# A change to a kernel

A Trainium2 kernel in raw Bass. Each change is traced through the code before it is run; then its result is given, and at the end why.

## The inputs

From the reference program:

~~~python
D_MODEL = 1024
BATCH = 1
SEQ = 256
DEPTH = 2
DEC_BATCH = 8
DEC_SEQ = 4
PAST_LEN = 2048
PAGE_SIZE = 128
N_A_LAYERS = (DEPTH + 1) // 2
N_C_LAYERS = DEPTH // 2
HA_HEADS = 4
HA_DK = 128
HA_DV = 128
HA_FDIM = HA_HEADS * HA_DK
HA_WIDTH = HA_HEADS * HA_DV
SC_WIDTH = D_MODEL - HA_WIDTH
SC_KERNEL = 3
EVEN_IN = 2 * HA_FDIM + 2 * HA_WIDTH + 3 * SC_WIDTH
EVEN_SPLITS = (HA_FDIM, 2 * HA_FDIM, 2 * HA_FDIM + HA_WIDTH, 2 * HA_FDIM + 2 * HA_WIDTH,
               2 * HA_FDIM + 2 * HA_WIDTH + SC_WIDTH, 2 * HA_FDIM + 2 * HA_WIDTH + 2 * SC_WIDTH)
GLA_HEADS = 4
GLA_KEY = D_MODEL // 2
GLA_VAL = D_MODEL
GLA_DK = GLA_KEY // GLA_HEADS
GLA_DV = GLA_VAL // GLA_HEADS
GLA_RANK = 16
GLA_NORMALIZER = 16.0
ODD_IN = 2 * GLA_KEY + 2 * GLA_VAL + GLA_RANK
ODD_SPLITS = (GLA_KEY, 2 * GLA_KEY, 2 * GLA_KEY + GLA_VAL, 2 * GLA_KEY + 2 * GLA_VAL)
MEM_LEN = 256
MEM_HEADS = 4
MEM_HD = D_MODEL // MEM_HEADS
N_GROUPS = 4
EXP_PER_GROUP = 8
TOP_K = 2
D_EXPERT = 512
~~~

The reference program's inputs, by name, type and shape:

~~~text
x_prompt: float32 [1, 256, 1024]
x_sample: float32 [8, 4, 1024]
state_hgrn: float32 [1, 8, 4, 128, 128]
state_conv: float32 [1, 8, 2, 512]
state_gla: float32 [1, 8, 4, 128, 256]
cache_mem_k: float32 [2, 8, 256, 4, 256]
cache_mem_v: float32 [2, 8, 256, 4, 256]
mem_prompt: float32 [1, 256, 1024]
w_in_a: float32 [1, 1024, 3584]
lb_a: float32 [1, 512]
conv_w: float32 [1, 512, 3]
gnorm_a: float32 [1, 128]
w_out_a: float32 [1, 1024, 1024]
w_in_c: float32 [1, 1024, 3088]
w_gk2: float32 [1, 16, 512]
b_gk2: float32 [1, 512]
gnorm_c: float32 [1, 256]
w_out_c: float32 [1, 1024, 1024]
w_mq: float32 [2, 1024, 1024]
w_mk: float32 [2, 1024, 1024]
w_mv: float32 [2, 1024, 1024]
w_mo: float32 [2, 1024, 1024]
ln_g: float32 [2, 3, 1024]
ln_b: float32 [2, 3, 1024]
w_grp: float32 [2, 1024, 4]
b_grp: float32 [2, 4]
w_er: float32 [2, 4, 1024, 8]
b_er: float32 [2, 4, 8]
w_gate: float32 [2, 4, 8, 1024, 512]
w_up: float32 [2, 4, 8, 1024, 512]
w_down: float32 [2, 4, 8, 512, 1024]
~~~

## The kernel

This version passes the check below. Parts that the changes do not touch are left out, as marked.

~~~python
from contextlib import ExitStack
import concourse.bass as bass
from concourse import mybir
ALU = mybir.AluOpType
ACT = mybir.ActivationFunctionType
AX = mybir.AxisListType
F32 = mybir.dt.float32
I32 = mybir.dt.int32
P = 128
# ... lines 10 to 15 stand in the diff
        self.eng, self.own, self.base, self.n, self.told = eng, own, base, 0, {}
    def step(self, ins):
        self.n += 1
        ins.then_inc(self.own, 1)
        self.eng.wait_ge(self.own, self.base + self.n)
    def tell(self, ins, sem, base=0):
        self.told[sem.name] = self.told.get(sem.name, 0) + 1
        ins.then_inc(sem, 1)
        self.eng.wait_ge(sem, base + self.told[sem.name])
def build(nc, I, O):
    _, SEQ, D = I["x_prompt"].shape
    DB, DS, _ = I["x_sample"].shape
    NA, _, HEADS, DK, HDV = I["state_hgrn"].shape
    NC_, GDV = I["state_gla"].shape[0], I["state_gla"].shape[4]
    DEPTH, _, MEM, MH, MHD = I["cache_mem_k"].shape
    GROUPS, EPG, DE = I["b_er"].shape[1], I["b_er"].shape[2], 512
    CW = I["conv_w"].shape[1]
    NE = GROUPS * EPG
    KC = D // P
    NS = DB * DS
    NT = SEQ + NS
    PT_ = SEQ // P
    ROWS = [P] * PT_ + [NS]
    TT = len(ROWS)
    ORDER = [PT_] + list(range(PT_))
    HALF = 512
    SLOTS = 4
# ... lines 43 to 46 left out
    UNITS = 12
# ... lines 48 to 50 left out
    QUAD = 32
    NEAR = 6
    SL = 3
    MT_ = MEM // P
    RANK = I["w_gk2"].shape[1]
    ALPHA = (2.0 * DEPTH) ** 0.25
    LN_EPS, RMS_EPS = 1e-5, 1e-6
    assert NA == 1 and NC_ == 1 and DEPTH == 2 and PT_ == 2 and DK == P and DS == 4 and D == 1024
    DVC = [HDV // P, GDV // P]
    def cols(t):
        return slice(t * P, t * P + ROWS[t])
    ctx = ExitStack()
    with ctx:
        sems = {}
        def S(name):
            if name not in sems:
                sems[name] = ctx.enter_context(nc.semaphore(name))
# ... lines 68 to 84 stand in the diff
        XT = sb("XT", [P, KC, NT])
        GB = sb("GB", [P, 2, D])
        convw = sb("convw", [P, CW // P, 3])
        gnorm = [sb(f"gnorm{l}", [P, DVC[l]]) for l in range(2)]
        wgz = sb("wgz", [P, KC, RANK])
        wgk2 = sb("wgk2", [RANK, HEADS * DK])
        bgk2 = sb("bgk2", [P, HEADS])
        gz = sb("gz", [RANK, NT])
        router_w = sb("router_w", [P, KC, GROUPS + NE])
# ... lines 94 to 102 stand in the diff
        ps = ctx.enter_context(nc.psum_tensor("ps", [P, 8, HALF], F32))
        class Region:
            def __init__(self):
                self.at = 0
# ... lines 107 to 118 left out
        memT = MEMB[:, 0, 0:KC * MEM].rearrange("p (k m) -> p k m", k=KC)
        MK = MEMB[:, 0, KC * MEM:].rearrange("p (i d) -> p i d", i=MT_)
        VP = MEMB[:, 1, 0:MT_ * D].rearrange("p (i d) -> p i d", i=MT_)
# ... lines 122 to 125 left out
        MIX = []
        for l in range(2):
            r, nv = Region(), DVC[l] * P
            m = dict(q=r.take(HEADS, NT), k=r.take(HEADS, NT), b=r.take(HEADS, NT),
                     g=r.take(HEADS * DVC[l], NT), v=r.take(TT, HEADS * nv),
                     qkd=r.take(2 * NT), kexp_all=r.take(DB * P),
                     o=mixed, ktok=r.take(TT, P), sq=r.take(DVC[l], NT), rs=r.take(NT),
                     s1=r.take(nv), sf=r.take(nv), dec=[r.take(DB + PT_), small[:, :, :].rearrange("p a b -> p (a b)")[:, 0:DB + PT_]],
                     s0=r.take(DB, nv), near=r.take(NEAR, QUAD), diag=r.take(QUAD), st=r.take(TT, P), kd1=r.take(NT))
            m["qd"] = m["qkd"][:, 0:NT]
            m["conv_rows"] = m["qkd"][:, 0:CW]
            m["kexp"] = m["kexp_all"][0:NS, :].rearrange("p (b d) -> p b d", b=DB)
            spare = GB[:, :, :].rearrange("p a d -> p (a d)")
            m["qk"] = [x[:, 0:(LEVELS - 1) * NT].rearrange("p (v t) -> p v t", v=LEVELS - 1) for x in (spare, shared)]
            m["kd"] = [m["qkd"][:, NT:2 * NT], m["kd1"]]
            m["tmp"] = m["o"][:, 0:HEADS, :]
            m["so"] = m["sq"].rearrange("p c t -> p (c t)")[:, 0:2 * nv].rearrange("p (r v) -> p r v", r=2)
            if l == 0:
                m["conv"] = [r.take(CW // P, NT) for _ in range(3)]
                m["up"], m["us"] = r.take(CW // P, SEQ + 2), r.take(CW // P, DB, 6)
                conv_tok = r.take(CW, rows=2 + 2 * DB)
                conv_tail = r.take(CW // P, 2 + 2 * DB)
            assert r.at <= O_AT
            MIX.append(m)
        def halves(x, lv, upto):
            v = x[:, 0:upto].rearrange("p (n two h) -> p n two h", two=2, h=(1 << lv) // 2)
            return v[:, :, 0, :], v[:, :, 1, :]
        conv_in = MIX[0]["conv_rows"][0:2 * DB, :]
        r = Region()
        QT = r.take(KC, NT)
        KV = [r.take(MT_, D) for _ in range(3)]
        KT = [r.take(KC, MEM) for _ in range(2)]
        PR = r.take(MH, MEM)
        PRT = r.take(MT_, MH * P)
        SS, SST = r.take(MEM), r.take(MT_, P)
# ... lines 161 to 177 left out
        units = []
# ... lines 179 to 200 left out
            return ring_slot(l, n % RING).rearrange("p (j k n) -> p j k n", j=GANG, k=per)
        def wslot(l, name):
            return W[:, UNIT[l, name] % SLOTS, :].rearrange("p (k n) -> p k n", k=KC)
# ... lines 204 to 210 stand in the diff
        jobs = {}
        order = []
        def plan(stage, *names):
            jobs.setdefault(stage, [])
            for name in names:
                jobs[stage].append((len(order), name))
# ... lines 217 to 223 stand in the diff
                if name[0] != "v":
                    plan(stage, *[("feat", name, c) for c in range(4)])
                else:
# ... lines 227 to 233 stand in the diff
            plan(("fill", l), ("memtok", "mv0", 0), ("memtok", "mv0", 1), ("memtok", "mv1", 0))
            plan(("fill", l), *[("kt", "kt", j) for j in range(4)])
            plan(("xt", 1 + 3 * l), *[("xt", t, h) for t in (PT_, 0) for h in range(2)])
            plan(("fill", l), ("memtok", "mv1", 1))
# ... lines 238 to 242 left out
        def number(stage, name=None):
            return max(n for n, j in jobs[stage] if name is None or j[1] == name) + 1
        def part(stage, after=None, upto=None):
            lo = number(stage, after) if after else 0
            hi = number(stage, upto) if upto else number(stage)
            return [j for j in jobs[stage] if lo <= j[0] < hi]
        BETWEEN = [
            {(0, 1): 2, (0, 2): 1, (0, 3): 2, (0, 4): 1, (1, 1): 2, (1, 2): 1, (1, 3): 2, (1, 4): 1,
             (2, 1): 5, (2, 2): 1, (2, 3): 1, (2, 4): 1, (3, 1): 2, (3, 2): 1, (3, 3): 1, (3, 4): 4, (4, 0): 1},
            {(0, 1): 1, (0, 2): 1, (0, 3): 5, (0, 4): 1, (1, 1): 1, (1, 3): 1,
             (2, 1): 1, (2, 3): 1, (3, 1): 1, (3, 3): 1, (3, 4): 4, (4, 0): 1},
        ]
        def between(l, h, place):
            lo = sum(n for at, n in BETWEEN[l].items() if at < (h, place))
            return jobs["fill", l][lo:lo + BETWEEN[l].get((h, place), 0)]
        def done_in_head(l, n):
            name = units[n][1]
# ... lines 260 to 266 left out
        per_layer = dict(
# ... lines 268 to 270 left out
            rms=HEADS, state_new=HEADS, state_out=32 * HEADS, early_out=16 * HEADS, kt_full=4 * DB, kt_a=2 * DB, kt_d=2 * DB, ssc=DB, ssel=DB, osel=DB, os_ps=1, smax=1, sexp=1, sp_ready=1, spt_ps=1, spt_sb=1, psc=PT_,
            pmax=PT_, pexp=PT_, pr_ready=PT_, prt_ps=PT_, prt_sb=PT_, po_ps=PT_, oa_ready=TT, pv_done=DB,
            memk_out=16, logits=TT, assigned=1, ranks=1, counts=1, rounds_known=1, gdiff=1, gexp=1)
# ... lines 274 to 287 stand in the diff
                    i = 2 * l + (name[:2] == "mo")
                    sp.wait_ge(S("mix_unit"), 2 * i + int(name[-1]) + 1)
                else:
                    stage = [s for s in (("in", l), ("fill", l), ("mq", l)) if name in [j[1][1] for j in jobs[s]]][0]
                    sp.wait_ge(S("pipe_full"), number(stage, name))
            n = 0
            rm1 = None
            for l in range(DEPTH):
# ... lines 296 to 300 left out
                def load_dense(n):
                    sp.dma_start(W[:, n % SLOTS, :], I["dense"][DENSE.index(units[n])]).then_inc(S(f"w_in{n % SLOTS}"), 16)
                def ring_done(r):
                    sp.wait_ge(S(f"unit_done{l - 1}"), rm1 * (GANGS * UNITS) + (GANGS * UNITS - RING + r + 1))
# ... lines 305 to 315 stand in the diff
                early, late, s0 = slice(0, DB // 2), slice(DB // 2, DB), MIX[l]["s0"]
                n = start + SLOTS
                for h in range(HEADS):
                    while done_in_head(l, n - SLOTS) <= h:
# ... lines 320 to 322 left out
                    sp.wait_ge(S("state_half"), count_at("state_half", l, h + 1))
                    sp.dma_start(s_out[h][:, early], s0[:, early]).then_inc(S("early_out"), 16)
                    sp.wait_ge(S("state_new"), count_at("state_new", l, h + 1))
                    sp.dma_start(s_out[h][:, late], s0[:, late]).then_inc(S("state_out"), 16)
                    sp.dma_start(p_out[h], MIX[l]["sf"]).then_inc(S("state_out"), 16)
                    sp.wait_ge(S("early_out"), count_at("early_out", l, 16 * (h + 1)))
                    if h + 1 < HEADS:
                        sp.dma_start(s0[:, early], s_in[h + 1][:, early]).then_inc(S(f"s0_in{l}"), 16)
                    sp.wait_ge(S("state_out"), count_at("state_out", l, 32 * (h + 1)))
                    if h + 1 < HEADS:
                        sp.dma_start(s0[:, late], s_in[h + 1][:, late]).then_inc(S(f"s0_in{l}"), 16)
                def load_unit(n, gang):
                    rows = expert_rows[n % UNITS]
                    sp.dma_start(ring_slot(l, n % RING).unsqueeze(1), rows[:, bass.ds(gang + l * GANGS, 1), :]).then_inc(S(f"ring{n % RING}_in{l}"), 16)
                caches = [I[name][l, b].rearrange("(i p) h d -> p i (h d)", p=P) for name in ("cache_mem_k", "cache_mem_v") for b in range(DB)]
                for i in range(2 * DB):
                    if i == 0:
                        sp.wait_ge(S("rms"), count_at("rms", l, HEADS))
# ... lines 341 to 347 left out
                    elif i == 3:
                        sp.wait_ge(S("mix_unit"), 2 * (2 * l) + 2)
                        if l == 0:
                            sp.wait_ge(S("stores"), 32)
                    elif i < DB + 4:
                        sp.wait_ge(S("kt_full"), count_at("kt_full", l, 4 * (i - 3)))
                    elif i < DB + 6:
                        sp.wait_ge(S("ssc"), count_at("ssc", l, i - 5))
                    else:
                        sp.wait_ge(S("pv_done"), count_at("pv_done", l, i - 6 - DB + 1))
                    sp.dma_start(KV[HOMES[i]], caches[i]).then_inc(S(f"kv_in{HOMES[i]}"), 16)
                for r in range(RING):
                    if ring_units[r]:
                        used(UNIT[l, ring_units[r]])
                    elif not ring_units[:r].count(None):
                        sp.wait_ge(S("memk_out"), 16 * (l + 1))
                        sp.wait_ge(S("memv_out"), 16 * (l + 1))
                        sp.wait_ge(S("oa_ready"), count_at("oa_ready", l, TT))
                    load_unit(r, 0)
                sp.wait_ge(S("rounds_known"), count_at("rounds_known", l, 1))
                rm1 = sp.value_load(rounds[0:1, 0:1], min_val=0, max_val=ROUNDS - 1)
                with sp.Fori(0, rm1 * (GANGS // 2) + (GANGS // 2 - 1)) as ii:
                    for n in range(2 * UNITS):
                        sp.wait_ge(S(f"unit_done{l}"), ii * (2 * UNITS) + (n + 1))
                        load_unit(n + RING, (ii * 2 + (n + RING) // UNITS) % GANGS)
                for n in range(2 * UNITS - RING):
                    sp.wait_ge(S(f"unit_done{l}"), rm1 * (GANGS * UNITS) + ((GANGS - 2) * UNITS + n + 1))
                    load_unit(n + RING, GANGS - 2 + (n + RING) // UNITS)
        @block.gpsimd
# ... lines 377 to 417 stand in the diff
            for l in range(2):
                load(gnorm[l][:], I[("gnorm_a", "gnorm_c")[l]][0].rearrange("(c p) -> p c", p=P), "small_in")
# ... lines 420 to 425 stand in the diff
                def exponents(h):
                    b, qk, kd, dec = m["b"][:, h, :], m["qk"][h % 2], m["kd"][h % 2], m["dec"][h % 2]
                    pool.wait_ge(S("b_ready"), count_at("b_ready", l, h + 1))
# ... lines 429 to 453 left out
                if l == 0:
                    pool.wait_ge(S("pipe_free"), number(("fill", l), "ct"))
                    pool.dma_start(O["conv_p"][0, 0], conv_tok[0:2, :]).then_inc(S("stores"), 16)
                    pool.dma_start(O["conv_s"][0].rearrange("b j w -> (b j) w"), conv_tok[2:2 + 2 * DB, :]).then_inc(S("stores"), 16)
                pool.wait_ge(S("pipe_free"), number(("fill", l), "mk1"))
# ... lines 459 to 463 left out
                pool.wait_ge(S("pipe_free"), number(("fill", l)))
                pool.dma_start(O["mem_v"][l, 0].rearrange("(i p) h d -> p i (h d)", p=P), VP).then_inc(S("memv_out"), 16)
# ... lines 466 to 470 left out
            for n, t in enumerate(ORDER):
                pool.wait_ge(S("ln_done"), 3 * (LNS - 1) + n + 1)
                dst = O["y_prompt"][0, t * P:(t + 1) * P, :] if t < PT_ else O["y_sample"].rearrange("b t d -> (b t) d")
                pool.dma_start(dst, X[0:ROWS[t], t, :]).then_inc(S("stores"), 16)
# ... lines 475 to 478 left out
        def _(pe):
            mm, tr = pe.matmul, pe.transpose
# ... lines 481 to 483 left out
            def run_jobs(stage, some=None):
                for n, (kind, name, c) in jobs[stage] if some is None else some:
                    if n >= 2:
                        pe.wait_ge(S("pipe_free"), n - 1)
                    bank = ps[:, 6 + n % 2, :]
# ... lines 489 to 508 stand in the diff
                            last = mm(bank[0:RANK, 0:NT], wgz[:, k, :], XT[:, k, :], start=(k == 0), stop=(k == KC - 1))
                    elif kind == "gk":
                        if c == 0:
                            pe.wait_ge(S("pipe_free"), number(("in", 1), "gz"))
                        last = mm(bank[:, 0:NT], wgk2[:, c * P:(c + 1) * P], gz[:], start=True, stop=True)
                    elif kind == "tok":
# ... lines 515 to 517 left out
                        for k in range(KC):
                            if c < PT_:
                                last = mm(bank[:, :], XT[:, k, cols(c)], w[:, k, :], start=(k == 0), stop=(k == KC - 1))
                                continue
# ... lines 522 to 538 stand in the diff
                    elif kind == "ct":
                        pe.wait_ge(S("conv_u"), 1)
                        for k in range(CW // P):
                            last = tr(bank[0:2 + 2 * DB, k * P:(k + 1) * P], conv_tail[:, k, :], ident)
                    elif kind == "kt":
                        if c == 0:
                            pe.wait_ge(S("pipe_free"), number(stage, "mk1"))
# ... lines 546 to 549 left out
                if stage[0] != "fill" and (some is None or some and some[-1][0] + 1 == number(stage)):
                    pe.wait_ge(S("pipe_free"), number(stage))
# ... lines 552 to 568 left out
            def mixer(l):
# ... lines 570 to 573 left out
                for h in range(HEADS):
# ... lines 575 to 582 left out
                    for t in range(PT_):
                        at = lambda a, n: slice(t * P + a, t * P + a + n)
# ... lines 585 to 603 left out
                    if l and h == HEADS // 2:
                        pe.wait_ge(S("pipe_free"), number(("fill", l), "v1"))
# ... lines 606 to 728 left out
            def logits(l, t):
                stage = ("xt", 2 + 3 * l)
                xt = [j for j in jobs[stage] if j[1][1] == t]
# ... lines 732 to 736 left out
                for k in range(KC):
                    if k % 4 == 0:
                        pe.wait_ge(S("pipe_free"), xt[k // 4][0] + 1)
# ... lines 740 to 742 left out
            def moe(l):
# ... lines 744 to 821 left out
                            for u in range(4):
                                unit(odd * UNITS + 8 + u, turn, HT, [4, 5])
                pe.wait_ge(S(f"y_sb{l}"), rm1 * GANGS + (GANGS + 1))
# ... lines 825 to 841 stand in the diff
                run_jobs(("xt", 1 + 3 * l), by_tile[:4])
                run_jobs(("fill", l), between(l, HEADS, 0))
                run_jobs(("xt", 1 + 3 * l), by_tile[4:])
# ... lines 845 to 852 left out
        def _(act):
            st = Steps(act, S("act_step"))
            fn = act.activation
            def load_gb(inst):
# ... lines 857 to 859 left out
                act.dma_start(GB[:, 0, :], I["ln_g"][l, n].partition_broadcast(P)).then_inc(S("gb_in"), 16)
                act.dma_start(GB[:, 1, :], I["ln_b"][l, n].partition_broadcast(P)).then_inc(S("gb_in"), 16)
            def empty_jobs(stage, some=None):
                for n, (kind, name, c) in jobs[stage] if some is None else some:
                    act.wait_ge(S("pipe_full"), n + 1)
                    bank = ps[:, 6 + n % 2, :]
                    l = stage[1]
                    m = MIX[l] if l < 2 else None
                    full = bank[:, 0:NT]
                    if kind == "xt":
                        src = bank.rearrange("p (k t) -> p k t", k=4)[:, :, 0:ROWS[name]]
                        ins = fn(XT[:, 4 * c:4 * c + 4, cols(name)], src, ACT.Copy)
                    elif kind == "feat" and name[:2] == "mq":
                        ins = fn(QT[:, 4 * int(name[2]) + c, :], full, ACT.Copy, scale=float(MHD) ** -0.5)
                    elif kind == "feat" and name in ("bg", "cg", "h"):
                        ins = fn(m["conv"][("bg", "cg", "h").index(name)][:, c, :], full, ACT.Copy)
                    elif kind == "feat" and name == "f":
                        ins = fn(m["b"][:, c, :], full, ACT.Copy)
                    elif kind == "feat" and name == "q" and l == 0:
                        ins = fn(m["q"][:, c, :], full, ACT.Silu)
                    elif kind == "feat" and name == "q":
                        ins = fn(m["q"][:, c, :], full, ACT.Copy, scale=float(DK) ** -0.5)
                    elif kind == "feat" and name == "k":
                        ins = fn(m["k"][:, c, :], full, ACT.Copy)
                    elif kind == "feat":
                        ins = fn(m["g"][:, 4 * (name == "g1") + c, :], full, ACT.Silu)
                    elif kind == "gz":
                        ins = fn(gz[:], bank[0:RANK, 0:NT], ACT.Copy)
                    elif kind == "gk":
                        ins = fn(m["b"][:, c, :], full, ACT.Identity, bias=bgk2[:, c:c + 1])
                    elif kind == "tok":
                        at = HALF * (name == "v1")
                        if c < PT_:
                            ins = fn(m["v"][:, c, at:at + HALF], bank, ACT.Copy)
# ... lines 894 to 901 stand in the diff
                        ins = fn(dst[:, c, at:at + HALF], bank, ACT.Copy)
                    elif kind == "ct":
                        ins = fn(conv_tok, bank[0:2 + 2 * DB, :], ACT.Copy)
                    elif kind == "kt":
                        ins = fn(KTP[:, 2 * c:2 * c + 2, :].rearrange("p c m -> p (c m)"), bank, ACT.Copy)
                    ins.then_inc(S("pipe_free"), 1)
            def mixer(l):
                m, dvc = MIX[l], DVC[l]
                z, tmp = m["b"], m["tmp"]
                stage = ("in", l)
                empty_jobs(stage, part(stage, upto=GATES[l]))
                act.wait_ge(S("pipe_free"), number(stage, GATES[l]))
# ... lines 914 to 963 left out
            def norm(inst, tiles=range(TT)):
                if inst % 3 == 0:
                    act.preload_act_table_set(EXP_AND_LN)
                for n in tiles:
                    R = ROWS[ORDER[n]]
# ... lines 969 to 1021 left out
            def moe(l):
# ... lines 1023 to 1027 left out
                def move_gathered(it):
                    act.wait_ge(S(f"xg_ps0{l}"), it + 1)
                    fn(XG[:, 0:4, :].rearrange("p k c -> p (k c)"), ps[:, 0, :], ACT.Copy).then_inc(S(f"xg_a{l}"), 1)
                move_gathered(0)
                with act.Fori(0, rm1 + 1) as rd:
                    with act.Fori(0, GANGS) as p:
# ... lines 1034 to 1039 left out
                        act.wait_ge(S(f"ht_ps{l}"), it + 1)
                        fn(HT.rearrange("p f c -> p (f c)"), ps[:, 2, :], ACT.Copy).then_inc(S(f"ht{l}"), 1)
                        act.wait_ge(S(f"pwt_ps{l}"), it + 2)
# ... lines 1043 to 1049 stand in the diff
                norm(1 + 3 * l, (0, 1))
                empty_jobs(("xt", 1 + 3 * l), by_tile[:4])
                norm(1 + 3 * l, (2,))
                empty_jobs(("fill", l), between(l, HEADS, 0))
                empty_jobs(("xt", 1 + 3 * l), by_tile[4:])
                attention(l)
                by_tile = jobs["xt", 2 + 3 * l]
                norm(2 + 3 * l, (0, 1))
                empty_jobs(("xt", 2 + 3 * l), by_tile[:4])
                norm(2 + 3 * l, (2,))
                empty_jobs(("xt", 2 + 3 * l), by_tile[4:])
# ... lines 1061 to 1066 left out
        def _(dve):
            st = Steps(dve, S("dve_step"))
            step, tell = st.step, st.tell
            tt, ts, stt, cp, red = (dve.tensor_tensor, dve.tensor_scalar, dve.scalar_tensor_tensor,
                                    dve.tensor_copy, dve.tensor_reduce)
            def bc(ap, *shape):
                return ap.to_broadcast(list(shape))
            def conv_head(m):
                dve.memset(m["up"][:, :, 0:2], 0.0)
                dve.wait_ge(S("conv_ps"), 1)
                for c in range(CW // P):
                    ins = cp(m["us"][:, c, :, 0:2], ps[:, 0, c * 16:(c + 1) * 16].rearrange("p (b j) -> p b j", b=DB))
                step(ins)
                dve.wait_ge(S("small_in"), 16 * 6)
            def by_stream(x):
                return x[:, :, SEQ:].rearrange("p c (b t) -> p c b t", b=DB)
            def conv_gate(m):
                _, cg, hh = m["conv"]
                up, us, C = m["up"], m["us"], CW // P
                dve.wait_ge(S("pipe_free"), number(("fill", 0), "h"))
# ... lines 1087 to 1094 left out
            def conv_taps(m, js):
                up, us, C = m["up"], m["us"], CW // P
# ... lines 1097 to 1103 left out
                if js[-1] == 2:
                    tell(tt(outs, outs, m["conv"][0], ALU.mult), S("conv_done"))
            def mixer(l):
# ... lines 1107 to 1114 stand in the diff
                a = m["tmp"]
                step(stt(tf, zf, 0.0, tf, ALU.min, ALU.subtract))
# ... lines 1117 to 1120 left out
                for h in range(HEADS):
                    dve.tensor_tensor_scan(m["b"][:, h, :], carry[:], a[:, h, :], 0.0, ALU.mult, ALU.add).then_inc(S("b_ready"), 1)
# ... lines 1123 to 1130 left out
                        ins = tt(er, er, qr, ALU.mult)
                    tell(ins, S("qk_ready"))
                if l == 0:
# ... lines 1134 to 1139 stand in the diff
                    tell(tt(m["qd"], m["qd"], m["q"][:, h, :], ALU.mult), S("qd_ready"))
                    for t in range(TT):
                        R, L, bank = ROWS[t], (NEAR if t < PT_ else SL), (0, 1, 2)[t]
                        dve.wait_ge(S("score_ps"), count_at("score_ps", l, TT * h + t + 1))
                        near, scores = m["near"][0:R, 0:L, :], m["st"][:, t, :]
                        tt(near, ps[0:R, bank, 0:L * QUAD].rearrange("p (a c) -> p a c", a=L), bands[0:R, 0:L, :], ALU.mult).then_inc(S("near"), 1)
# ... lines 1146 to 1186 left out
            def norm(inst, src=None):
                dve.wait_ge(S("gb_in"), 32 * inst)
                i = 2 * ((inst - 1) // 3) + ((inst - 1) % 3)
                for n, t in enumerate(ORDER):
                    R = ROWS[t]
# ... lines 1192 to 1213 left out
            def attention(l):
# ... lines 1215 to 1218 left out
                def select(b, bank, sem):
                    x, mine = ps[:, bank, 0:MEM], bmask[:, b:b + 1]
                    tell(stt(SS, x, mine, SS, ALU.mult, ALU.add) if b else ts(SS, x, mine, None, ALU.mult), S(sem))
# ... lines 1222 to 1262 left out
            def moe(l):
# ... lines 1264 to 1297 left out
                def one_hots(e):
                    tt(PG, io, bc(KEY[:, :, e].unsqueeze(3), P, TT, GANG, CAP), ALU.is_equal).then_inc(S(f"pg_part{l}"), 1)
# ... lines 1300 to 1311 left out
                dve.wait_ge(S("zeros"), l + 1)
# ... lines 1313 to 1315 left out
                def move_gathered(it):
                    dve.wait_ge(S(f"xg_ps1{l}"), it + 2)
                    cp(XG[:, 4:8, :].rearrange("p k c -> p (k c)"), ps[:, 1, :]).then_inc(S(f"xg_d{l}"), 1)
                def add_scattered(n):
                    t, j, bank = n // 2, n % 2, 7 - n % 2
# ... lines 1321 to 1329 left out
                with dve.Fori(0, rm1 + 1) as rd:
# ... lines 1331 to 1347 left out
                    ts(key, key, -float(CAP), None, ALU.add).then_inc(S(f"round_end{l}"), 1)
                    dve.wait_ge(S(f"round_end{l}"), rd + 1)
                for n in range(SCATTERS):
# ... lines 1351 to 1360 stand in the diff
                attention(l)
# ... lines 1362 to 1371 stand in the diff
    cols = {(0, name): (wia, a) for name, a in _COLS[0].items()} | {(1, name): (wic, a) for name, a in _COLS[1].items()}
    for l in range(2):
        for name, w in (("mk", inputs["w_mk"][l]), ("mv", inputs["w_mv"][l]), ("mq", inputs["w_mq"][l]), ("mo", inputs["w_mo"][l]),
# ... lines 1375 to 1380 stand in the diff
    out["router"] = _np.stack([_rows_by_partition(_np.concatenate([inputs["w_grp"][l], *inputs["w_er"][l]], axis=1)).reshape(P, -1) for l in range(2)])
    def gangs(w, rows):
        l, g, e, r, c = w.shape
        w = w.reshape(l, g * e // 4, 4, 4, P, rows * c).transpose(0, 1, 3, 4, 2, 5)
# ... lines 1385 to 1388 left out
def kernel(**inputs):
# ... lines 1390 to 1393 left out
    arrays, I, O = {}, {}, {}
    for name, a in {**{name: inputs[name] for name in _INS}, **_laid_out(inputs)}.items():
        a = _np.ascontiguousarray(a)
# ... lines 1397 to 1403 stand in the diff
        ("conv_p", (like["state_conv"][0], 1) + tuple(like["state_conv"][2:])),
        ("gla_p", (like["state_gla"][0], 1) + tuple(like["state_gla"][2:])),
        ("mem_k", (depth, 1, mem, mh, mhd)), ("mem_v", (depth, 1, mem, mh, mhd)),
        ("hgrn_s", like["state_hgrn"]), ("conv_s", like["state_conv"]), ("gla_s", like["state_gla"]),
    ]
    for name, shape in outs:
        O[name] = nc.dram_tensor(f"out_{name}", tuple(shape), F32, kind="ExternalOutput").ap()
    build(nc, I, O)
    r = _run(nc, [arrays], core_ids=[0])
    return tuple(r.results[0][f"out_{name}"] for name, _ in outs)
~~~

## The check

Each version is built for the chip and then run in the instruction-level simulator with its race detector on. The run must end, and the outputs must be finite and agree with the reference within bounds. A version can fail by a data race, a semaphore race, a deadlock, NaN or inf, wrong values, a read of memory that it has not written, or a refusal by the build. The simulator fills memory that was never written with NaN and refuses most reads of bytes that still belong to an earlier tile.

## Change 1, to the kernel above

~~~diff
--- before.py
+++ after.py
@@ -10,6 +10,8 @@
 EXP_AND_LN = "natural_log_exp_and_others"
 _COLS = ({"f": 512, "q": 0, "g": 1536, "v": 1024, "bg": 2048, "cg": 2560, "h": 3072},
          {"q": 0, "k": 512, "g": 2048, "g1": 2560, "v": 1024, "v1": 1536})
+CONSTS = [("ones", 128), ("eye", 128), ("upper", 128), ("iota", 128), ("fold", 32), ("bands", 192), ("own", 2), ("bmask", 8),
+          ("carry", 288), ("valid", 3), ("eps", 2), ("rev", 8)]
 DENSE = [(l, name) for l in range(2) for name in (*_COLS[l], "mk0", "mk1", "mv0", "mv1", "out0", "out1", "mq0", "mq1", "mo0", "mo1")]
 class Steps:
     def __init__(self, eng, own, base=0):
@@ -68,17 +70,15 @@
             return sems[name]
         def sb(name, shape, dt=F32):
             return ctx.enter_context(nc.sbuf_tensor(name, shape, dt))
-        ones = sb("ones", [P, P])
-        eye = sb("eye", [P, P])
-        ident = eye[:]
-        bands = sb("bands", [P, NEAR, QUAD])
-        fold = sb("fold", [P, NS])
-        own = sb("own", [P, 2])
-        upper = sb("upper", [P, P])
-        iota = sb("iota", [P, P])
-        bmask = sb("bmask", [P, DB])
-        carry = sb("carry", [P, NT])
-        valid = sb("valid", [P, TT])
+        const = sb("const", [P, sum(n for _, n in CONSTS)])
+        def given(name, *shape):
+            at = sum(n for c, n in CONSTS[:[c for c, _ in CONSTS].index(name)])
+            v = const[:, at:at + dict(CONSTS)[name]]
+            return v.rearrange("p (a b) -> p a b", a=shape[0]) if shape else v
+        ones, eye, upper, iota, fold = (given(name) for name in ("ones", "eye", "upper", "iota", "fold"))
+        ident = eye
+        bands = given("bands", NEAR)
+        own, bmask, carry, valid, eps, rev = (given(name) for name in ("own", "bmask", "carry", "valid", "eps", "rev"))
         W = sb("W", [P, SLOTS, KC * HALF])
         MEMB = sb("MEMB", [P, 2, KC * HALF])
         X = sb("X", [P, TT, D])
@@ -94,9 +94,7 @@
         router_b = sb("router_b", [P, GROUPS + NE])
         stat = sb("stat", [P, 2, 6])
         mv = sb("mv", [P, 4])
-        eps = sb("eps", [P, 2])
         small = sb("small", [P, 16, 4])
-        rev = sb("rev", [P, EPG])
         rounds = sb("rounds", [1, 1], I32)
         SCR_WORDS = nc.sbuf_bytes_remaining // 4 - 8
         scr = sb("scr", [P, SCR_WORDS])
@@ -204,7 +202,7 @@
         def ring_order(l, n):
             return [r for r in range(RING) if l and ring_units[r] and UNIT[l - 1, ring_units[r]] % SLOTS == n % SLOTS][0] if l else n
         def loads_in(n):
-            return sum(1 for m in range(n % SLOTS, n + 1, SLOTS) if units[m])
+            return sum(1 for m in range(n % SLOTS, n + 1, SLOTS) if units[m] and m)
         def unit_landed(eng, l, name):
             n = UNIT[l, name]
             eng.wait_ge(S(f"w_in{n % SLOTS}"), 16 * loads_in(n))
@@ -217,7 +215,6 @@
                 order.append((stage, name))
         def plan_xt(inst):
             plan(("xt", inst), *[("xt", t, h) for t in (ORDER if inst % 3 == 2 else (0, PT_, 1)) for h in range(2)])
-        plan_xt(0)
         for l in range(DEPTH):
             for name, _ in in_cols[l]:
                 stage = ("fill" if name in ("bg", "cg", "h", "v1") else "in", l)
@@ -227,7 +224,6 @@
                     plan(stage, *[("tok", name, t) for t in range(TT)])
                 if l == 1 and name == "k":
                     plan(stage, ("gz", "gz", 0), *[("gk", "gk", c) for c in range(4)])
-            plan(("fill", l), *[("mt", i, h) for i in range(MT_) for h in range(2)])
             plan(("fill", l), *[("memtok", f"mk{j}", i) for j in range(2) for i in range(MT_)])
             if l == 0:
                 plan(("fill", l), ("ct", "ct", 0))
@@ -274,14 +270,15 @@
         def count_at(name, l, n):
             return l * per_layer[name] + n
         LNS = 3 * DEPTH
-        mem_src = I["mem_prompt"][0].rearrange("(i p) d -> p i d", p=P)
         expert_rows = I["experts"].rearrange("l g u p n -> u p (l g) n")
         block = ctx.enter_context(nc.Block())
         @block.sync
         def _(sp):
-            for t in range(PT_):
-                sp.dma_start(X[:, t, :], I["x_prompt"][0, t * P:(t + 1) * P, :]).then_inc(S("x_in"), 16)
-            sp.dma_start(X[0:NS, PT_, :], I["x_sample"].rearrange("b t d -> (b t) d")).then_inc(S("x_in"), 16)
+            sp.dma_start(XT[:].rearrange("p k t -> p (k t)"), I["xt"]).then_inc(S("xt_in"), 16)
+            for c in range(4):
+                sp.dma_start(W[:, 0, c * KC * P:(c + 1) * KC * P], I["first"][c]).then_inc(S(f"first_in{c}"), 16)
+                if c == 0:
+                    sp.dma_start(const[:], I["consts"]).then_inc(S("const_in"), 16)
             def used(n):
                 l, name = units[n][:2]
                 if name.startswith("out") or name.startswith("mo"):
@@ -305,11 +302,15 @@
                 for n in sorted(range(start, start + SLOTS), key=lambda n: ring_order(l, n)):
                     if l:
                         ring_done(ring_order(l, n))
-                    load_dense(n)
-                    if n == start:
-                        if l:
-                            ring_done(5)
-                        sp.dma_start(VP, mem_src).then_inc(S("mem_in"), 16)
+                    if n:
+                        load_dense(n)
+                    if n == start + 1 and l == 0:
+                        for t in range(PT_):
+                            sp.dma_start(X[:, t, :], I["x_prompt"][0, t * P:(t + 1) * P, :]).then_inc(S("x_in"), 16)
+                        sp.dma_start(X[0:NS, PT_, :], I["x_sample"].rearrange("b t d -> (b t) d")).then_inc(S("x_in"), 16)
+                if l:
+                    ring_done(4)
+                sp.dma_start(MEMB[:, 0, 0:KC * MEM], I["mem_t"]).then_inc(S("mem_in"), 16)
                 if l:
                     sp.wait_ge(S("ln_done"), 9 * l)
                 sp.dma_start(MIX[l]["s0"], s_in[0]).then_inc(S(f"s0_in{l}"), 16)
@@ -377,41 +378,6 @@
         def _(pool):
             st = Steps(pool, S("pool_step"))
             pool.dma_start(conv_in, I["state_conv"][0].rearrange("b j w -> (b j) w")).then_inc(S("conv_in"), 16)
-            st.step(pool.memset(ones[:], 1.0))
-            st.step(pool.memset(eps[:, 0:1], RMS_EPS))
-            st.step(pool.memset(eps[:, 1:2], LN_EPS))
-            st.step(pool.memset(bands[:], 0.0))
-            st.step(pool.affine_select(out=ident, in_=ones[:], compare_op=ALU.is_equal, fill=0.0, base=0,
-                                       pattern=[[1, P]], channel_multiplier=-1))
-            st.tell(pool.affine_select(out=upper[:], in_=ones[:], compare_op=ALU.is_gt, fill=0.0, base=0,
-                                       pattern=[[1, P]], channel_multiplier=-1), S("consts"))
-            for g in range(P // QUAD):
-                rows = slice(g * QUAD, (g + 1) * QUAD)
-                st.step(pool.tensor_copy(bands[rows, 0, :], ident[rows, rows]))
-                for lv in range(1, NEAR):
-                    B = 1 << lv
-                    right = bands[rows, lv, :].rearrange("p (n two h) -> p n two h", two=2, h=B // 2)[:, :, 1, :]
-                    one = ones[rows, 0:QUAD].rearrange("p (n two h) -> p n two h", two=2, h=B // 2)[:, :, 1, :]
-                    st.step(pool.affine_select(out=right, in_=one, compare_op=ALU.is_ge, fill=0.0, base=0,
-                                               pattern=[[-B, QUAD // B], [0, B // 2]], channel_multiplier=1))
-                    st.step(pool.affine_select(out=right, in_=right, compare_op=ALU.is_ge, fill=0.0, base=B // 2 - 1,
-                                               pattern=[[B, QUAD // B], [0, B // 2]], channel_multiplier=-1))
-            for j in range(MH):
-                quarter = bmask[j * NS:(j + 1) * NS, :]
-                st.step(pool.affine_select(out=quarter, in_=ones[j * NS:(j + 1) * NS, 0:DB], compare_op=ALU.is_ge, fill=0.0, base=0,
-                                           pattern=[[-DS, DB]], channel_multiplier=1))
-                st.step(pool.affine_select(out=quarter, in_=quarter, compare_op=ALU.is_ge, fill=0.0, base=DS - 1,
-                                           pattern=[[DS, DB]], channel_multiplier=-1))
-            for j in range(MH):
-                rows = slice(j * NS, (j + 1) * NS)
-                st.step(pool.tensor_copy(fold[rows, :], ident[rows, rows]))
-                st.step(pool.tensor_copy(own[rows, :], bmask[rows, :].rearrange("p (r j) -> p r j", r=2)[:, :, j]))
-            st.step(pool.memset(carry[:], 1.0))
-            st.step(pool.memset(carry[:, 0:SEQ].rearrange("p (t c) -> p t c", c=P)[:, :, 0], 0.0))
-            st.step(pool.memset(carry[:, SEQ:NT].rearrange("p (b t) -> p b t", t=DS)[:, :, 0], 0.0))
-            st.step(pool.memset(valid[:], 1.0))
-            st.step(pool.memset(valid[:, TT - 1:TT], 0.0))
-            st.tell(pool.memset(valid[0:NS, TT - 1:TT], 1.0), S("tables"))
             def load(dst, src, sem):
                 pool.dma_start(dst, src, allow_slow_non_contiguous=True).then_inc(S(sem), 16)
             load(convw[:], I["conv_w"][0].rearrange("(c p) j -> p c j", p=P), "small_in")
@@ -420,6 +386,7 @@
             load(wgz[:].rearrange("p k n -> p (k n)"), I["wgz"], "small_in")
             load(wgk2[:], I["w_gk2"][0], "small_in")
             load(bgk2[:], I["b_gk2"][0].rearrange("(c p) -> p c", p=P), "small_in")
+            pool.wait_ge(S("const_in"), 16)
             for l in range(DEPTH):
                 m = MIX[l]
                 tt = pool.tensor_tensor
@@ -489,20 +456,22 @@
                     l = stage[1]
                     if kind == "xt":
                         t, h = name, c
-                        if h == 0 and stage[1] == 0:
-                            pe.wait_ge(S("x_in"), 16 * TT)
-                            pe.wait_ge(S("consts"), 1)
-                        elif h == 0:
+                        if h == 0:
                             pe.wait_ge(S("ln_done"), 3 * (stage[1] - 1) + ORDER.index(t) + 1)
                         for k in range(4):
                             last = tr(bank[:, k * P:k * P + ROWS[t]], X[0:ROWS[t], t, (4 * h + k) * P:(4 * h + k + 1) * P],
                                       ident[0:ROWS[t], 0:ROWS[t]])
                     elif kind == "feat":
-                        if c == 0:
+                        if (l, name) == DENSE[0]:
+                            pe.wait_ge(S(f"first_in{c}"), 16)
+                        elif c == 0:
                             unit_landed(pe, l, name)
                         w = wslot(l, name)
+                        if (l, name) == DENSE[0]:
+                            w = W[:, 0, c * KC * P:(c + 1) * KC * P].rearrange("p (k n) -> p k n", k=KC)
                         for k in range(KC):
-                            last = mm(bank[:, 0:NT], w[:, k, c * P:(c + 1) * P], XT[:, k, :], start=(k == 0), stop=(k == KC - 1))
+                            a = 0 if (l, name) == DENSE[0] else c * P
+                            last = mm(bank[:, 0:NT], w[:, k, a:a + P], XT[:, k, :], start=(k == 0), stop=(k == KC - 1))
                     elif kind == "gz":
                         pe.wait_ge(S("small_in"), 16 * 6)
                         for k in range(KC):
@@ -522,17 +491,11 @@
                             for q in range(4):
                                 last = mm(bank[q * NS:(q + 1) * NS, 0:P], XT[:, k, SEQ:NT], w[:, k, q * P:(q + 1) * P],
                                           start=(k == 0), stop=(k == KC - 1))
-                    elif kind == "mt":
-                        i, h = name, c
-                        if i == 0 and h == 0:
-                            pe.wait_ge(S("mem_in"), 16 * (l + 1))
-                        for k in range(4):
-                            last = tr(bank[:, k * P:(k + 1) * P], VP[:, i, (4 * h + k) * P:(4 * h + k + 1) * P], ident)
                     elif kind == "memtok":
                         if c == 0:
                             unit_landed(pe, l, name)
                         if name == "mk0" and c == 0:
-                            pe.wait_ge(S("pipe_free"), n)
+                            pe.wait_ge(S("mem_in"), 16 * (l + 1))
                         w = wslot(l, name)
                         for k in range(KC):
                             last = mm(bank, memT[:, k, c * P:(c + 1) * P], w[:, k, :], start=(k == 0), stop=(k == KC - 1))
@@ -825,17 +788,15 @@
                 pe.wait_ge(S(f"pwt_sb{l}"), rm1 * GANGS + (GANGS + 1))
                 scatter(rm1 * GANGS + GANGS, range(SCATTERS))
                 pe.wait_ge(S(f"acc{l}"), rm1 * (GANGS * SCATTERS) + (GANGS + 1) * SCATTERS)
-            pe.wait_ge(S("consts"), 1)
-            mm(ps[:, 0, 0:P], ones[:], upper[:], start=True, stop=True).then_inc(S("iota_ps"), 1)
-            run_jobs(("xt", 0))
+            pe.wait_ge(S("xt_in"), 16)
             for l in range(DEPTH):
+                run_jobs(("in", l))
                 if l == 0:
-                    pe.wait_ge(S("iota_ready"), 1)
+                    pe.wait_ge(S("const_in"), 16)
                     pe.wait_ge(S("conv_in"), 16)
                     for c in range(CW // P):
                         last = tr(ps[:, 0, c * 16:(c + 1) * 16], conv_in[:, c * P:(c + 1) * P], ident[0:2 * DB, 0:2 * DB])
                     last.then_inc(S("conv_ps"), 1)
-                run_jobs(("in", l))
                 mixer(l)
                 project_out(l, MIX[l]["o"], "out", 1 + 3 * l)
                 by_tile = jobs["xt", 1 + 3 * l]
@@ -894,8 +855,6 @@
                         else:
                             for q in range(4):
                                 ins = fn(m["v"][0:NS, c, at + q * P:at + (q + 1) * P], bank[q * NS:(q + 1) * NS, 0:P], ACT.Copy)
-                    elif kind == "mt":
-                        ins = fn(memT[:, 4 * c:4 * c + 4, name * P:(name + 1) * P], bank.rearrange("p (k t) -> p k t", k=4), ACT.Copy)
                     elif kind == "memtok":
                         at = HALF * int(name[2])
                         dst = MK if name[:2] == "mk" else VP
@@ -1043,7 +1002,7 @@
                         fn(PWT, ps[:, 6, 0:NT], ACT.Copy).then_inc(S(f"pwt_sb{l}"), 1)
                         act.wait_ge(S(f"unit_done{l}"), it * UNITS + 12)
                         fn(Y, ps[:, 4:6, :].rearrange("p j n -> p (j n)"), ACT.Copy).then_inc(S(f"y_sb{l}"), 1)
-            empty_jobs(("xt", 0))
+            act.wait_ge(S("const_in"), 16)
             for l in range(DEPTH):
                 mixer(l)
                 by_tile = jobs["xt", 1 + 3 * l]
@@ -1107,8 +1066,6 @@
                 m, dvc = MIX[l], DVC[l]
                 nv = dvc * P
                 dv = nv
-                if l == 0:
-                    conv_head(m)
                 z = m["b"]
                 dve.wait_ge(S("softplus"), count_at("softplus", l, 1))
                 zf, tf = (x.rearrange("p h t -> p (h t)") for x in (z, m["tmp"]))
@@ -1134,6 +1091,8 @@
                     dve.wait_ge(S("k_ready"), 1)
                 decayed(0)
                 dve.wait_ge(S("pipe_free"), number(("in", l)))
+                if l == 0:
+                    conv_head(m)
                 for h in range(HEADS):
                     dec, s0 = m["dec"][h % 2], m["s0"]
                     dve.wait_ge(S("qd_exp"), count_at("qd_exp", l, h + 1))
@@ -1351,10 +1310,8 @@
                     dve.wait_ge(S(f"scat{l}"), rm1 * (GANGS * SCATTERS) + (GANGS * SCATTERS + n + 1))
                     add_scattered(n)
                 dve.wait_ge(S(f"acc{l}"), rm1 * (GANGS * SCATTERS) + (GANGS + 1) * SCATTERS)
-            dve.wait_ge(S("iota_ps"), 1)
-            step(cp(iota[:], ps[:, 0, 0:P]))
-            tell(ts(rev[:], iota[:, 0:EPG], -1.0, float(EPG), ALU.mult, ALU.add), S("iota_ready"))
-            dve.wait_ge(S("tables"), 1)
+            dve.wait_ge(S("const_in"), 16)
+            dve.wait_ge(S("x_in"), 16 * TT)
             for l in range(DEPTH):
                 mixer(l)
                 norm(1 + 3 * l)
@@ -1362,10 +1319,34 @@
                 norm(2 + 3 * l)
                 moe(l)
                 norm(3 + 3 * l, ACC)
-_INS = ["x_prompt", "x_sample", "state_hgrn", "state_conv", "state_gla", "cache_mem_k", "cache_mem_v", "mem_prompt",
+_INS = ["x_prompt", "x_sample", "state_hgrn", "state_conv", "state_gla", "cache_mem_k", "cache_mem_v",
         "lb_a", "conv_w", "gnorm_a", "gnorm_c", "w_gk2", "b_gk2", "ln_g", "ln_b", "b_grp", "b_er"]
 def _rows_by_partition(w):
     return w.reshape(w.shape[0] // P, P, w.shape[1]).swapaxes(0, 1)
+def _constants():
+    import numpy as _np
+    p, n = _np.arange(P), _np.arange(P)
+    q = p % 32
+    c = {"ones": _np.ones((P, P)), "eye": _np.eye(P), "upper": n[None] > p[:, None], "iota": _np.tile(n, (P, 1))}
+    c["fold"] = q[:, None] == _np.arange(32)[None]
+    bands = _np.zeros((P, 6, 32))
+    bands[:, 0] = c["fold"]
+    for lv in range(1, 6):
+        size, at = 1 << lv, _np.arange(32)
+        same = (at[None] // size) == (q[:, None] // size)
+        bands[:, lv] = same & (at[None] % size >= size // 2) & (q[:, None] % size < size // 2)
+    c["bands"] = bands.reshape(P, -1)
+    bmask = q[:, None] // 4 == _np.arange(8)[None]
+    c["bmask"] = bmask
+    c["own"] = _np.stack([bmask[p, 4 * r + p // 32] for r in range(2)], axis=1)
+    carry = _np.ones((P, 288))
+    carry[:, 0:256:128] = 0
+    carry[:, 256::4] = 0
+    c["carry"] = carry
+    c["valid"] = _np.stack([p >= 0, p >= 0, p < 32], axis=1)
+    c["eps"] = _np.tile([1e-6, 1e-5], (P, 1))
+    c["rev"] = _np.tile(8 - _np.arange(8), (P, 1))
+    return _np.concatenate([_np.asarray(c[name], _np.float32).reshape(P, size) for name, size in CONSTS], axis=1)
 def _laid_out(inputs):
     import numpy as _np
     wia, wic = _np.asarray(inputs["w_in_a"][0]), _np.asarray(inputs["w_in_c"][0])
@@ -1375,6 +1356,11 @@
                         ("out", (inputs["w_out_a"], inputs["w_out_c"])[l][0])):
             cols |= {(l, f"{name}{j}"): (_np.asarray(w), 512 * j) for j in range(2)}
     out = {}
+    tokens = _np.concatenate([_np.asarray(inputs["x_prompt"])[0], _np.asarray(inputs["x_sample"]).reshape(-1, wia.shape[0])])
+    out["xt"] = _rows_by_partition(tokens.T).reshape(P, -1)
+    out["mem_t"] = _rows_by_partition(_np.asarray(inputs["mem_prompt"])[0].T).reshape(P, -1)
+    out["first"] = _np.stack([_rows_by_partition(cols[DENSE[0]][0][:, cols[DENSE[0]][1] + c * P:cols[DENSE[0]][1] + (c + 1) * P]).reshape(P, -1) for c in range(4)])
+    out["consts"] = _constants()
     out["dense"] = _np.stack([_rows_by_partition(cols[u][0][:, cols[u][1]:cols[u][1] + 512]).reshape(P, -1) for u in DENSE])
     rank = wic.shape[1] - 3072
     out["wgz"] = _np.ascontiguousarray(_rows_by_partition(wic[:, 3072:3072 + rank]).reshape(P, -1))
@@ -1397,7 +1383,7 @@
         arrays[f"in_{name}"] = a
         I[name] = nc.dram_tensor(f"in_{name}", a.shape, mybir.dt.from_np(a.dtype), kind="ExternalInput").ap()
     like = {k: inputs[k].shape for k in _INS}
-    depth, _, mem, mh, mhd = like["cache_mem_k"]
+    depth, _, mem, mh, mhd = inputs["cache_mem_k"].shape
     outs = [
         ("y_prompt", like["x_prompt"]), ("y_sample", like["x_sample"]),
         ("hgrn_p", (like["state_hgrn"][0], 1) + tuple(like["state_hgrn"][2:])),
~~~

### Trace

1. The diff, hunk by hunk.
 - `CONSTS` is a new table of names and widths.
 - The SBUF tensors `ones`, `eye`, `bands`, … become views of one tile, `const`. Separate `eps` and `rev` go.
 - `loads_in` no longer counts m = 0.
 - `plan_xt(0)` goes (6 jobs), and the `mt` plan goes (4 jobs per layer).
 - SP loads `XT`, `W[:,0]` in four pieces, `const`, later `X`, and `mem_t` into `MEMB[:,0]`. New semaphores are `xt_in`, `first_in{c}` and `const_in`.
 - Pool loses its table building, along with `consts` and `tables`.
 - PE: waits for xt, f and mk0 change, `mt` goes, the iota matmul goes, and the conv transposes move behind `run_jobs(("in", l))`.
 - ACT: the `mt` branch and `empty_jobs(("xt", 0))` go.
 - DVE: `conv_head` moves behind the wait for the in jobs, and iota/rev go.
 - Host: `_constants`, `xt`, `mem_t`, `first`, and `depth` taken from `inputs`.

2. Constants. The widths add up to 128·4 + 32 + 192 + 2 + 8 + 288 + 3 + 2 + 8 = 1047 words. `bands` is viewed as (6, 32), matching [P, NEAR, QUAD]. `carry` has zeros at 0, 128 and 256::4, as the memsets had. `valid` column 2 is p < 32. `eps` is 1e-6 then 1e-5, the old order. `rev` is 8 − n, as iota·(−1) + 8 gave. Band level lv needs column in the right half, row in the left half, same block; the old selects kept 0 ≤ p − Bn ≤ B/2 − 1 for right-half columns, which is the same. Each of Pool, PE, ACT and DVE has a `const_in` wait of 16 ahead of its mixer. PE's comes after the in jobs, whose matmuls use only `W`, `XT`, `wgz`, `wgk2` and `gz`. Values and order close.

3. First weights. Can `W[:,0]` be counted wrongly? Piece c is 1024 columns, seen as 8 × 128, and `w[:, k, 0:128]` is columns c·128.. of the unit `DENSE[0]` = (0, "f"). Each c waits for `first_in{c}` ≥ 16. For n = 4, `loads_in` counts only m = 4, so 16, and `w_in0` gets its first 16 from that load. For n = 8 it is 32. The counts agree, with `if n:` skipping the dense load of 0. That unit 0 is "f" is set in lines left out.

4. Memory operand. `mem_t` is [128, 2048] and fills `MEMB[:,0,0:2048]`, the `memT` view. PE waits for `mem_in` ≥ 16·(l+1) at mk0. At l = 1 `ring_done(4)` precedes the load, where it was 5. Does ACT then write `VP` in `MEMB[:,1]` while the last expert unit is read? ACT itself waits in moe for `unit_done` at `it * UNITS + 12`, and its VP write follows a `pipe_full` from a later PE matmul; the Trainium skill's TensorE page has matmuls complete in program order. Closed.

5. Residual and conv. `X` is now read by DVE's norm, after `x_in` ≥ 48. The conv transposes read `conv_in`, rows 0:16 of `qkd` columns 0:512, which overlap `kd[0]` (288:576) and `qd`. They now come behind the in jobs, while Pool's `exponents(0)` starts from `b_ready` ≥ 1. Whether another wait holds the `kd` write is in lines 429 to 453, left out. It stays an open possibility.

6. Job numbers. The removed jobs alter the lists that `BETWEEN` slices, and no hunk touches `BETWEEN`. Layer 0's fill list before: bg, cg, h give 12; mt 4; mk 4; ct 1; mv0 and mv1's first 3; kt 4; mv1's second 1. The total is 29. `BETWEEN[0]` sums to 6 + 6 + 8 + 8 + 1 = 29. Layer 1 before: v1 3 + 4 + 4 + 3 + 4 + 1 = 19, and `BETWEEN[1]` sums to 8 + 2 + 2 + 6 + 1 = 19. So the table matched the old lists exactly, and no left-out line adds fill jobs. Now the lists hold 25 and 15.

7. Slicing the 25 jobs of layer 0 by hand. Heads 0 and 1 take indices 0–11. (2,1) takes five, 12–16: mk0 twice, mk1 twice, ct. (2,2), (2,3), (2,4) take 17, 18, 19: mv0, mv0, mv1/0. (3,1) takes 20 and 21, kt 0 and 1. (3,2) takes kt 2, and (3,3) takes kt 3. (3,4) has lo = 24 and width 4, so the slice is index 24 alone: `("memtok", "mv1", 1)`. (4,0) has lo = 28 and is empty. Does it matter that mv1/1 moves from (4,0) to (3,4)?

8. The number of that job. The plan puts `plan(("xt", 1 + 3 * l), ...)`, four jobs, between kt and `("memtok", "mv1", 1)`. In layer 0 the in jobs are f, q, g (12) and v (3), 15 in all. Fill before the xt jobs is 24, so xt jobs have n = 39..42 and mv1/1 has n = 43. In `run_jobs`, n ≥ 2 gives `pe.wait_ge(S("pipe_free"), n - 1)`, which is 42. At place (3,4) only jobs 0..38 have been issued, and `pipe_free` rises once per emptied job, so it tops out at 39.

9. Can something raise it to 42? Jobs 39..42 are issued by PE in `run_jobs(("xt", 1 + 3 * l), by_tile[:4])`, after `mixer(l)` and `project_out` on the same in-order queue. ACT's `empty_jobs` uses the same `between` and for n = 43 waits for `pipe_full` ≥ 44, which PE never reaches. Both stand still; `pipe_free` is incremented only in `empty_jobs`. In the old slicing kt's four jobs sat at (3,4), and mv1/1 came behind by_tile[:4], so numbering and issue order agreed. Place (3,4) must be executed, since kt ran there. Nothing closes this.

10. Weighing. The unchanged `BETWEEN` against shortened fill lists strands PE at `pipe_free` ≥ 42 with 39 available, on every schedule, in head 3 of layer 0. The overlap of step 5 would come sooner if real, but depends on unseen waits. The forecast is a hang.

Verdict before the run: it deadlocks (chance of passing: 3 in 100).

### Result

The version failed with a data race.

~~~text
RaceCondition: Single-core race (core 0)
WRITE(scr) without proper synchronization with prior op WRITE(scr) that updates conv_in to 16, but this WRITE only waited on conv_in >= 0. The prior op is SDMA packets on SWDGE queue 0 (qPoolDynamic) engines 0,1,2,3,4,5,6,7,8,9,10,11,12,13,14,15 (#0 on engine 0).
Prior Instruction I-895 :  PL DMACopy out=[dt.float32@scr_set+6144:[[18767, 16], [1, 512]]] in=[dt.float32@in_state_conv_set:[[512, 16], [1, 512]]] queue=qPoolDynamic mode=Copy oob_is_err=True cce_op=AluOpType.bypass single_packet=False ant_dge_precooked=False  update:S[conv_in]+=16
Current Instruction I-920 :  PL TensorTensor out=[dt.float32@scr_set+6432:[[18767, 128], [1, 256]]] in=[dt.float32@scr_set+2431:[[18767, 128], [128, 2], [0, 128]], dt.float32@scr_set+2304:[[18767, 128], [1, 256]]] op=AluOpType.subtract 
~~~

## Trying a fix

Step 5's open overlap is real: I-895 loads `conv_in` at scr 6144, 512 words wide; I-920 is Pool's subtraction into `kd[0]`, from 6144 + 288 = 6432, having waited on conv_in >= 0. Formerly `conv_head` waited for `conv_ps` before DVE raised `b_ready`, which covered the load and the transposes reading it. Moving it behind `decayed(0)` set off the race. One repair puts that chain back before the scans; a Pool wait alone leaves `qd` and bank 0 unguarded. PE's transposes can follow the four f jobs, independent of later emptying. Steps 6 to 10 also found a fault that holds: four `mt` jobs left each fill list while `BETWEEN` kept them. Their slots, (2, 1) in layer 0 and (0, 3) in layer 1, shrink from 5 to 1.

~~~diff
--- before.py
+++ after.py
@@ -245,6 +245,6 @@
         BETWEEN = [
             {(0, 1): 2, (0, 2): 1, (0, 3): 2, (0, 4): 1, (1, 1): 2, (1, 2): 1, (1, 3): 2, (1, 4): 1,
-             (2, 1): 5, (2, 2): 1, (2, 3): 1, (2, 4): 1, (3, 1): 2, (3, 2): 1, (3, 3): 1, (3, 4): 4, (4, 0): 1},
-            {(0, 1): 1, (0, 2): 1, (0, 3): 5, (0, 4): 1, (1, 1): 1, (1, 3): 1,
+             (2, 1): 1, (2, 2): 1, (2, 3): 1, (2, 4): 1, (3, 1): 2, (3, 2): 1, (3, 3): 1, (3, 4): 4, (4, 0): 1},
+            {(0, 1): 1, (0, 2): 1, (0, 3): 1, (0, 4): 1, (1, 1): 1, (1, 3): 1,
              (2, 1): 1, (2, 3): 1, (3, 1): 1, (3, 3): 1, (3, 4): 4, (4, 0): 1},
         ]
@@ -791,6 +791,6 @@
             pe.wait_ge(S("xt_in"), 16)
             for l in range(DEPTH):
-                run_jobs(("in", l))
                 if l == 0:
+                    run_jobs(("in", 0), part(("in", 0), upto="f"))
                     pe.wait_ge(S("const_in"), 16)
                     pe.wait_ge(S("conv_in"), 16)
@@ -798,4 +798,5 @@
                         last = tr(ps[:, 0, c * 16:(c + 1) * 16], conv_in[:, c * P:(c + 1) * P], ident[0:2 * DB, 0:2 * DB])
                     last.then_inc(S("conv_ps"), 1)
+                run_jobs(("in", l), None if l else part(("in", 0), after="f"))
                 mixer(l)
                 project_out(l, MIX[l]["o"], "out", 1 + 3 * l)
@@ -1067,4 +1068,6 @@
                 nv = dvc * P
                 dv = nv
+                if l == 0:
+                    conv_head(m)
                 z = m["b"]
                 dve.wait_ge(S("softplus"), count_at("softplus", l, 1))
@@ -1092,6 +1095,4 @@
                 decayed(0)
                 dve.wait_ge(S("pipe_free"), number(("in", l)))
-                if l == 0:
-                    conv_head(m)
                 for h in range(HEADS):
                     dec, s0 = m["dec"][h % 2], m["s0"]
~~~

DVE again waits for `conv_ps` before `b_ready`, so Pool's write follows the load and PE's reads. The transposes need only `const_in` and `conv_in`, both issued early, so they cannot close a cycle. The slices now sum to 25 and 15, with kt at (3, 4) and mv1/1 at (4, 0). Left-out waits that leaned on removed jobs or on ring slot 4 instead of 5 are the remaining risk; it is moderate. Chance of passing: 74 in 100.

The patched version passed the check.

The pass confirms that the patched version has neither the race nor a hang; no chip ran it. No run tested the `BETWEEN` edits alone, nor the return of `conv_head(m)` alone. The move of `conv_head(m)` did not set off the race by itself: PE's `conv_in` wait stood ahead of the `f` jobs, ordered Pool as well, and was moved too. The patch cures the race, but q, g and v jobs now wait behind `const_in`, `conv_in` and the transposes. That `qd` and bank 0 stay unguarded under a Pool wait guesses at left-out lines. Another place: load `conv_in` into `conv_tok`'s rows (not run).

## Why change 1 failed

The rule, from the message: a write over a DMA's destination needs an order behind its completion. Before the change, Pool got that order at second hand, through `b_ready`, from DVE's `conv_ps` wait and PE's `conv_in` wait.

The second fault's rule, from `run_jobs`: job n waits for `pipe_free` ≥ n − 1, so a job that is issued ahead of two or more lower-numbered jobs never starts.

A chip could be harmed (not run). Pool is not ordered behind the moved PE transposes either: any order after them would have carried `conv_in` with it. Pool may overwrite the state first. The Trainium skill's DMA page also orders a landing only by its semaphore.

The trace in hindsight. Step 5 met the right bytes, "which overlap `kd[0]` (288:576)", then left the matter open on unseen Pool lines, and step 10 ranked it below the hang. It did not ask what had ordered that overlap before. The printed code answers: `conv_head(m)` stood at the top of DVE's `mixer`, ahead of the `b_ready` scans, and was one link from `conv_in` to Pool; PE's `conv_in` wait ahead of `run_jobs(("in", l))`, whose `f` jobs feed the scans through ACT, was another. The diff moves both waits later and adds no replacement.

The slicing in steps 6 to 9 recounts correctly on the printed lines: 25 and 15 jobs against sums of 29 and 19, with job 43 wanting 42 where 39 are available. That hang was never reached in a run: the race in the first head's exponents comes earlier, and the patched version lowers the two entries to match the lists.

To carry over. When a block with a wait is moved later on its engine, list the signals that engine raises between the old and new places, and check every buffer reuse on other engines that relied on the wait through those signals.
